# A change to a kernel

A Trainium2 kernel in raw Bass. Each change is traced through the code before it is run; then its result is given, and at the end why.

## The inputs

From the reference program:

~~~python
D_MODEL = 1024
BATCH = 1
SEQ = 256
DEPTH = 1
D_CONV = D_MODEL // 2
CONV_WIDTH = 31
N_RNN_HEADS = 4
RNN_HEAD_DIM = 128
D_RNN = N_RNN_HEADS * RNN_HEAD_DIM
RNN_CHUNK = 64
N_ATT_HEADS = 8
D_LATENT = 128
ATT_HEAD_DIM = 64
D_ATT = N_ATT_HEADS * ATT_HEAD_DIM
N_IDX_HEADS = 4
IDX_HEAD_DIM = 64
TOPK_MAX = 256
Q_BLOCK = 128
N_BUCKETS = 32
MAX_EXACT = N_BUCKETS // 2
MAX_DISTANCE = 128
N_EXPERTS = 32
TOPK_EXPERTS = 4
D_EXPERT = 256
D_SHARED = 256
ROUTE_SCALE = 2.5
MOE_BLOCK = 128
N_BRANCH = 3
DEEPNORM_ALPHA = (2 * DEPTH) ** 0.25
DEEPNORM_BETA = (8 * DEPTH) ** -0.25
LN_EPS = 1e-5
SPLITS = (2 * D_CONV,
          D_RNN, D_RNN, D_RNN, D_RNN,
          N_ATT_HEADS * D_LATENT, D_LATENT,
          N_IDX_HEADS * IDX_HEAD_DIM, IDX_HEAD_DIM, N_IDX_HEADS,
          N_BRANCH * D_MODEL)
N_IN = sum(SPLITS)
kernel_name = "hybrid_conv_hgrn2_dsa_moe_deepnorm"
_drawn_inputs = setup_inputs
def setup_inputs(seed: int = 0) -> dict:
    key = jax.random.key(seed)
    ks = jax.random.split(key, 32)
    f32 = jnp.float32
    def nrm(k, shape, scale):
        return jax.random.normal(k, shape, f32) * scale
    L, D, B = DEPTH, D_MODEL, DEEPNORM_BETA
    return {
        "x": nrm(ks[0], (BATCH, SEQ, D), 1.0),
        "ln_in_g": 1.0 + nrm(ks[1], (D,), 0.05),
        "ln_in_b": nrm(ks[2], (D,), 0.02),
        "w_in": nrm(ks[3], (L, D, N_IN), D ** -0.5),
        "b_in": nrm(ks[4], (L, N_IN), 0.02),
        "conv_dw": nrm(ks[5], (L, CONV_WIDTH, D_CONV), CONV_WIDTH ** -0.5),
        "conv_b": nrm(ks[6], (L, D_CONV), 0.02),
        "conv_ln_g": 1.0 + nrm(ks[7], (L, D_CONV), 0.05),
        "conv_ln_b": nrm(ks[8], (L, D_CONV), 0.02),
        "w_conv_proj": nrm(ks[9], (L, D_CONV, D), B * D_CONV ** -0.5),
        "hgrn_gamma": nrm(ks[10], (L, D_RNN), 0.5),
        "hgrn_norm_g": 1.0 + nrm(ks[11], (L, D_RNN), 0.05),
        "w_rnn_proj": nrm(ks[12], (L, D_RNN, D), B * D_RNN ** -0.5),
        "kv_norm_g": 1.0 + nrm(ks[13], (L, D_LATENT), 0.05),
        "w_uv": nrm(ks[14], (L, N_ATT_HEADS, D_LATENT, ATT_HEAD_DIM), B * D_LATENT ** -0.5),
        "w_att_proj": nrm(ks[15], (L, D_ATT, D), B * D_ATT ** -0.5),
        "rel_bias": nrm(ks[16], (N_BUCKETS, N_ATT_HEADS), 0.5),
        "w_out": nrm(ks[17], (L, D, D), B * D ** -0.5),
        "ln_mix_g": 1.0 + nrm(ks[18], (L, D), 0.05),
        "ln_mix_b": nrm(ks[19], (L, D), 0.02),
        "router_w": nrm(ks[20], (L, D, N_EXPERTS), D ** -0.5),
        "router_b": nrm(ks[21], (L, N_EXPERTS), 0.01),
        "w_expert_gu": nrm(ks[22], (L, N_EXPERTS, D, 2 * D_EXPERT), D ** -0.5),
        "w_expert_dn": nrm(ks[23], (L, N_EXPERTS, D_EXPERT, D), B * D_EXPERT ** -0.5),
        "w_shared_gu": nrm(ks[24], (L, D, 2 * D_SHARED), D ** -0.5),
        "w_shared_dn": nrm(ks[25], (L, D_SHARED, D), B * D_SHARED ** -0.5),
        "ln_ffn_g": 1.0 + nrm(ks[26], (L, D), 0.05),
        "ln_ffn_b": nrm(ks[27], (L, D), 0.02),
    }
def setup_inputs(seed=0):
    import zlib
    import numpy as np
    out = dict(_drawn_inputs(seed))
    spreads = {}
    factors = {'conv_b': 2.786,
     'conv_ln_b': 5.554,
     'hgrn_norm_g': 3.3,
     'kv_norm_g': 8.0,
     'ln_ffn_b': 3.12}
    for name, (base, spread) in spreads.items():
        noise = np.random.default_rng([zlib.crc32(name.encode()), seed]).standard_normal(out[name].shape)
        drawn = base * np.exp(spread * noise) if base else spread * noise
        out[name] = __import__('jax').numpy.asarray(drawn.astype(out[name].dtype))
    for name, factor in factors.items():
        out[name] = (out[name] * factor).astype(out[name].dtype)
    return out
~~~

## The kernel

This version passes the check below. Parts that the changes do not touch are left out, as marked.

~~~python
import math
from contextlib import ExitStack
# ... lines 3 to 8 stand in the diff
ACT = mybir.ActivationFunctionType
AX = mybir.AxisListType
P = 128
D = 1024
SEQ = 256
TB = SEQ // P
KD = D // P
# ... lines 16 to 25 left out
NE = 32
TOPE = 4
F_E = 256
ROUTE_SCALE = 2.5
ALPHA = 2.0 ** 0.25
EPS = 1e-5
CAP = 64
NPAIR = NE // 2
# ... lines 34 to 37 left out
SLOT = 4096
# ... lines 39 to 42 left out
POOL_F = 22912
HALVES = [1, 2, 4, 8, 16, 32, 64]
def build(nc, x, ln_in_g, ln_in_b, w_in, b_in, conv_dw, conv_b, conv_ln_g, conv_ln_b, w_conv_proj,
          hgrn_gamma, hgrn_norm_g, w_rnn_proj, kv_norm_g, w_uv, w_att_proj, rel_bias, w_out,
          ln_mix_g, ln_mix_b, router_w, router_b, w_expert_gu, w_expert_dn, w_shared_gu,
          w_shared_dn, ln_ffn_g, ln_ffn_b, c_f32, c_level, c_onehot, out):
# ... lines 49 to 51 left out
    with ctx:
        def sb(name, shape, dt=F32):
            return ctx.enter_context(nc.sbuf_tensor(name, shape, dt))
        def sem(name):
            return ctx.enter_context(nc.semaphore(name))
        ring = sb("ring", [P, WSLOTS * SLOT])
        h = sb("h", [P, TB, D])
        hT = sb("hT", [P, KD, SEQ])
        consts = sb("consts", [P, 7, P])
        level_mask = sb("level_mask", [P, 8, P], U8)
        params = sb("params", [P, P])
# ... lines 63 to 69 stand in the diff
        def part(n):
            used[0] += n
            assert used[0] <= POOL_F, used
            return pool[:, used[0] - n:used[0]]
        gb_conv = part(2 * D + 160)
        gb = gb_conv[:, 0:2 * D].rearrange("p (a d) -> p a d", a=2)
# ... lines 76 to 82 left out
        merged = aq_merged.rearrange("p (m t) -> p m t", m=KD)
# ... lines 84 to 105 left out
        fz, cum, ls, kT, qT, sgT = (part(1024) for _ in range(6))
# ... lines 107 to 111 left out
        wi = part(8).rearrange("p (b h) -> p b h", b=TB)
        dw = part(4 * TAPS).rearrange("p (c k) -> p c k", c=4)
        def hd(t, i):
# ... lines 115 to 121 stand in the diff
            assert at + n <= end, (region, at, n, end)
            regions[region][0] += n
            v = pool[:, at:at + n]
            if len(shape) == 2:
                return v.rearrange("p (a b) -> p a b", a=shape[0])
# ... lines 127 to 142 stand in the diff
        sel = mpart("biases", TB, NE)
        gate = mpart("biases", TB, NE)
        rank_in = mpart("biases", TB, NE)
        top8 = mpart("biases", TB, 8)
# ... lines 147 to 153 stand in the diff
        def banks(a, n=1):
            return ps[:, a:a + n, :].rearrange("p b n -> p (b n)")
        s_x = [sem("x_block0_loaded"), sem("x_block1_loaded")]; s_gb = sem("ln_in_params_loaded"); s_par = sem("param_rows_loaded"); s_rp = sem("other_small_params_loaded")
        s_con = sem("consts_loaded"); s_lm = sem("level_masks_loaded")
        s_w = [sem(f"weights_in_slot{i}") for i in range(WSLOTS + 3)]
        s_h = sem("h_ready"); s_hTp = sem("hT_in_psum"); s_hT = [sem("hT_block0_ready"), sem("hT_block1_ready")]
# ... lines 160 to 185 left out
        s_mg = sem("merged_ready"); s_rs = sem("mix_residual_ready")
        s_gb2 = sem("ln_mix_params_loaded"); s_gb3 = sem("ln_ffn_params_loaded")
# ... lines 188 to 198 stand in the diff
        q_v = sem("vector_order"); q_a = sem("scalar_order"); q_g = sem("gpsimd_order")
        def strip(w, c0, n=512):
# ... lines 201 to 204 left out
        for c0, last in ((0, 7), (512, 7), (COL_AQ, 9), (COL_AQ + 512, 11), (COL_RF, 13), (COL_RQ, 15),
                         (COL_RI, 17), (COL_RG, 19)):
            stream.append((strip(w_in2, c0), KD, 512))
            free_at.append(last)
        BRANCH = [(2, w_att_proj), (0, w_conv_proj), (1, w_rnn_proj)]
        T_BR = [19, 27, 35]
        for (g, w), t0 in zip(BRANCH, T_BR):
            stream.append((w[0].rearrange("(k p) n -> p k n", p=P), 4, D))
            free_at.append(t0 + 8)
            for half in range(2):
                stream.append((strip(w_in2, COL_GATE + g * D + half * 512), KD, 512))
# ... lines 216 to 219 left out
        for half in range(2):
# ... lines 221 to 251 left out
        B_RQ, B_RF, B_RG, B_AQ = COL_RQ // P, COL_RF // P, COL_RG // P, COL_AQ // P
        B_GATE, B_CB, B_CG, B_CLB, B_GAM, B_NG, B_QI, B_KI = 32, 56, 60, 64, 68, 72, 76, 78
# ... lines 254 to 258 left out
        ssq, crs = small[:, 12:14], small[:, 14:16]
# ... lines 260 to 268 left out
        def _(sp):
# ... lines 270 to 279 left out
            def load_item(i, q, j):
                s, _ = pair_item(0, q, j)
# ... lines 282 to 287 left out
            def load_pair(i, q):
                for j in range(3):
                    sp.wait_ge(s_dn if j == 2 else s_gu, i * 3 + (q - 2))
# ... lines 291 to 315 left out
            with sp.If(over(sp)):
                sp.wait_ge(s_dn, NPAIR)
                def load(e):
                    after_first(sp, o_dn, e, e)
                    sp.dma_start(wslot(0).rearrange("p (k n) -> p k n", k=KD), gu_d[e]).then_inc(o_w, 16)
                    sp.dma_start(wslot(1)[:, 0:2 * D].rearrange("p (f n) -> p f n", f=2), dn_d[e]).then_inc(o_w, 16)
# ... lines 322 to 324 left out
            for b in range(TB):
                sp.wait_ge(s_y, b + 1)
# ... lines 327 to 329 left out
        def _(pool_e):
            def rows(ap, n):
                return ap.rearrange("(a n) -> a n", a=1).to_broadcast((P, n))
            powers = [0]
            def power(t):
                powers[0] += 1
                pool_e.wait_ge(s_pin, powers[0])
                pool_e.tensor_tensor(t, t, minus_half.to_broadcast((P, t.shape[1])), ALU.pow).then_inc(s_pout, 1)
            pool_e.dma_start(dw_rows[0:TAPS, :], conv_dw[0]).then_inc(s_rp, 16)
            pool_e.dma_start(relb[0:NBUCKET, :], rel_bias).then_inc(s_rp, 16)
            pool_e.dma_start(buckets[0:NBUCKET, :], c_onehot).then_inc(s_rp, 16)
            pool_e.dma_start(row_bias[:, 0:128], rows(b_in[0, COL_IDX:COL_IDX + 128], 128)).then_inc(s_rp, 16)
            pool_e.dma_start(row_bias[:, 128:132], rows(b_in[0, COL_GATE - 4:COL_GATE], 4)).then_inc(s_rp, 16)
            pool_e.dma_start(ri_bias, rows(b_in[0, COL_RI:COL_RI + 512], 512)).then_inc(s_rp, 16)
            pool_e.dma_start(kvg, rows(kv_norm_g[0], 128)).then_inc(s_rp, 16)
            pool_e.memset(minus_half, -0.5).then_inc(q_g, 1)
# ... lines 346 to 356 stand in the diff
            pool_e.wait_ge(s_relu, 2)
            pool_e.dma_start(wuv, w_uv[0].rearrange("h c v -> c h v")).then_inc(s_uvl, 16)
            power(crs)
            power(rrs)
            pool_e.wait_ge(s_ot, 1)
            pool_e.dma_start(rw, router_w[0].rearrange("(k p) e -> p k e", p=P)).then_inc(s_ro, 16)
            pool_e.dma_start(rb, rows(router_b[0], NE)).then_inc(s_ro, 16)
            pool_e.wait_ge(s_turn, T_BR[1] + KD)
            for i, a in enumerate((ln_mix_g, ln_mix_b)):
                pool_e.dma_start(gb[:, i, :], rows(a[0], D)).then_inc(s_gb2, 16)
            pool_e.wait_ge(s_mg, 8)
            pool_e.iota(iota_c, [[1, CAP]], base=0, channel_multiplier=0,
# ... lines 369 to 375 stand in the diff
                power(rstd[:, b:b + 1])
        @block.scalar
        def _(act):
            q = [0]
            def link(ins):
# ... lines 381 to 391 stand in the diff
            act.wait_ge(s_prT, 1)
# ... lines 393 to 399 stand in the diff
            act.wait_ge(s_lbv, 2)
            nc.scalar.activation(lb_a, lb_a, ACT.Ln)
            link(nc.scalar.activation(lb_ln, lb, ACT.Ln, bias=1.0, scale=-1.0))
            act.sem_inc(s_lba, 1)
            def evac(t, outs, sem_out):
                act.wait_ge(s_turn, t + 1)
                for n, (dst, bias) in enumerate(outs):
                    ins = nc.scalar.activation(dst, banks(t % 2)[:, n * SEQ:(n + 1) * SEQ], ACT.Identity, bias=bias)
                    ins.then_inc(sem_out, 1)
                done[sem_out] = done.get(sem_out, 0) + len(outs)
                act.wait_ge(sem_out, done[sem_out])
                act.sem_inc(s_free[t % 2], 1)
            done = {}
            evac(1, [(qiT[:, 0, :], col(B_QI)), (qiT[:, 1, :], col(B_QI + 1))], s_qk)
            evac(2, [(kiT, col(B_KI))], s_qk)
            def conv_gate(c):
# ... lines 416 to 419 left out
                nc.scalar.activation(gate_tmp[:, c % 2, :], banks(t % 2)[:, SEQ:2 * SEQ], ACT.Sigmoid,
                                     bias=col(4 + c)).then_inc(s_sig, 1)
            conv_gate(0)
            act.wait_ge(s_cTp, 1)
            nc.scalar.copy(cT, banks(5)[:, 0:SEQ]).then_inc(s_cT, 1)
# ... lines 425 to 451 left out
            nc.scalar.activation(cum, cum, ACT.Ln, bias=1.0).then_inc(s_ha, 1)
# ... lines 453 to 460 left out
            nc.scalar.activation(fz, fz, ACT.Ln, bias=1.0).then_inc(s_ha, 1)
            evac(14, [(hd(qT, 2 + z), col(B_RQ + 2 + z)) for z in range(2)], s_rq)
            for n, bk in enumerate((2, 6, 2)):
                act.wait_ge(s_pTp, n + 1)
                nc.scalar.copy(probsT[:, n].rearrange("p h t -> p (h t)"), banks(bk, 2)).then_inc(s_pT, 1)
# ... lines 466 to 471 left out
            for i in range(2):
                t = 17 + i
                act.wait_ge(s_turn, t + 1)
                for z in range(2):
                    ins = nc.scalar.activation(hd(sgT, 2 * i + z), banks(t % 2)[:, z * SEQ:(z + 1) * SEQ], ACT.Sigmoid,
                                               bias=col(B_RG + 2 * i + z))
# ... lines 478 to 481 left out
            nc.scalar.copy(aT.rearrange("p c t -> p (c t)"), banks(6, 2)).then_inc(s_aT, 1)
            def branch_gate(br, m):
# ... lines 484 to 490 left out
                nc.scalar.activation(gate_tmp[:, n % 2, :], banks(t % 2)[:, 0:SEQ], ACT.Tanh, scale=0.5,
                                     bias=col(B_GATE + 8 * BRANCH[br][0] + m)).then_inc(s_sig, 1)
# ... lines 493 to 497 left out
            for m in range(KD):
# ... lines 499 to 501 left out
                if m == 6:
                    act.wait_ge(s_cn, 1)
                    for c in range(4):
                        ins = nc.scalar.activation(conv[:, c, :], conv[:, c, :], ACT.Silu, bias=col(B_CLB + c), scale=col(B_CG + c))
                    ins.then_inc(s_cT2, 1)
            for m in range(KD):
                branch_gate(1, m)
                if m == 0:
                    act.wait_ge(s_on, 1)
# ... lines 511 to 517 stand in the diff
            nc.scalar.activation(silu_s.rearrange("p f t -> p (f t)"), banks(T_SH % 2), ACT.Silu).then_inc(s_ssl, 1)
            act.wait_ge(s_ssl, 1)
            act.sem_inc(s_free[T_SH % 2], 1)
            act.wait_ge(s_xp, 1)
            nc.scalar.copy(xT.rearrange("p k s -> p (k s)"), banks(0, 2)).then_inc(s_xc, 1)
            def pair(i, q, last=False):
                p = i * 3 + q
                act.wait_ge(s_gu, p + 1)
                if not (isinstance(p, int) and p == 0):
                    act.wait_ge(s_hid, p)
                nc.scalar.activation(silu_e, banks(2)[:, 0:F_E], ACT.Silu).then_inc(s_sl, 1)
                if not last:
                    act.wait_ge(s_xp, p + 2)
                    nc.scalar.copy(xT.rearrange("p k s -> p (k s)"), banks(0, 2)).then_inc(s_xc, 1)
# ... lines 532 to 538 stand in the diff
                for q in range(3):
                    pair(i, q)
            pair(NPAIR // 3, 0, last=True)
            with act.If(over(act)):
                def over_silu(e):
                    act.wait_ge(o_up, e + 1)
                    after_first(act, o_h, e, e)
                    nc.scalar.activation(silu_s.rearrange("p f t -> p (f t)"), banks(0), ACT.Silu).then_inc(o_sl, 1)
# ... lines 547 to 550 left out
        def _(dve):
            q = [0]
            V = nc.vector
            def step(ins):
                q[0] += 1
                ins.then_inc(q_v, 1)
            def sync():
                dve.wait_ge(q_v, q[0])
            def link(ins):
                step(ins)
                sync()
            def ask_rsqrt(dst, src, scale=1.0, eps=EPS):
                rs[0] += 1
                V.tensor_scalar(dst, src, scale, eps, ALU.mult, ALU.add).then_inc(s_pin, 1)
            def rsqrt(dst, src, scale=1.0):
                ask_rsqrt(dst, src, scale)
                dve.wait_ge(s_pout, rs[0])
            rs = [0]
            def layer_norm(t, i, done, eps=EPS, stats_done=False, gb_ready=None):
                if not stats_done:
                    for half in range(2):
                        step(V.bn_stats(stats[:, 2 * i + half, :], t[:, half * 512:(half + 1) * 512]))
                sync()
                link(V.bn_aggr(mv[:, i, :], stats[:, 2 * i:2 * i + 2, :].rearrange("p a s -> p (a s)")))
                ask_rsqrt(rstd[:, i:i + 1], mv[:, i, 1:2], eps=eps)
                if gb_ready:
                    dve.wait_ge(*gb_ready)
                link(V.scalar_tensor_tensor(t, t, mv[:, i, 0:1], gb[:, 0, :], ALU.subtract, ALU.mult))
                dve.wait_ge(s_pout, rs[0])
                V.scalar_tensor_tensor(t, t, rstd[:, i:i + 1], gb[:, 1, :], ALU.mult, ALU.add).then_inc(done, 1)
            for b in range(TB):
                dve.wait_ge(s_x[b], 16)
                layer_norm(h[:, b, :], b, s_h, gb_ready=(s_gb, 32))
            dve.wait_ge(s_h, 2)
            step(V.memset(u_pad[:, :, 0:TAPS - 1], 0.0))
            dve.wait_ge(s_hTp, 2)
            V.tensor_copy(hT[:, 4:8, P:SEQ], banks(5).rearrange("p (k t) -> p k t", k=4)).then_inc(s_hT[1], 1)
            dve.wait_ge(s_pr, 1)
            link(V.tensor_scalar(params[:, B_GATE:B_GATE + 24], params[:, B_GATE:B_GATE + 24], 0.5, None, ALU.mult))
            link(V.tensor_tensor(lb, params[:, B_GAM:B_GAM + 4], params[:, B_GAM:B_GAM + 4], ALU.subtract))
# ... lines 591 to 594 left out
            link(V.tensor_tensor(lb, lb, lb, ALU.subtract))
# ... lines 596 to 599 left out
            link(V.tensor_tensor(lb_a, lb_a, lb, ALU.add))
            dve.wait_ge(s_turn, 1)
            dve.wait_ge(s_rp, 16 * 7)
            for b in range(TB):
                step(V.tensor_tensor(c_tok_major[:, b, :], banks(0)[:, 256 * b:256 * b + 128], row_bias[:, 0:128], ALU.add))
# ... lines 605 to 616 left out
            def conv_in(c):
                t = 3 + c
                dve.wait_ge(s_sig, c + 1)
                V.scalar_tensor_tensor(u_pad[:, c, TAPS - 1:UW], banks(t % 2)[:, 0:SEQ], col(c),
                                       gate_tmp[:, c % 2, :], ALU.add, ALU.mult).then_inc(s_u, 1)
# ... lines 622 to 684 left out
            V.tensor_tensor(cum, ls, fz, ALU.subtract).then_inc(s_hp, 1)
# ... lines 686 to 700 left out
            for b in range(TB):
                t = 15 + b
                dve.wait_ge(s_turn, t + 1)
                V.tensor_tensor(v_tok[:, b, :], banks(t % 2), ri_bias, ALU.add).then_inc(s_rv, 1)
# ... lines 705 to 739 left out
            def merge(br, m):
# ... lines 741 to 744 left out
                if br == 0:
                    V.scalar_tensor_tensor(merged[:, m, :], gate_tmp[:, n % 2, :], 1.0, y, ALU.add, ALU.mult).then_inc(s_mg, 1)
                    dve.wait_ge(s_mg, n + 1)
                    dve.sem_inc(s_free[t % 2], 1)
                else:
                    link(V.scalar_tensor_tensor(gate_tmp[:, n % 2, :], gate_tmp[:, n % 2, :], 1.0, y, ALU.add, ALU.mult))
                    dve.sem_inc(s_free[t % 2], 1)
                    V.tensor_tensor(merged[:, m, :], merged[:, m, :], gate_tmp[:, n % 2, :], ALU.add).then_inc(s_mg, 1)
# ... lines 753 to 763 left out
            for m in range(KD):
# ... lines 765 to 769 left out
                if m == 1:
                    dve.wait_ge(s_mean, 1)
                    V.tensor_tensor(conv, conv, over_blocks(banks(7)[:, 0:SEQ]), ALU.subtract).then_inc(s_cen, 1)
                    dve.wait_ge(s_cen, 1)
                    V.tensor_tensor(conv_sq, conv, conv, ALU.mult).then_inc(s_sqr, 1)
                if m == 3:
                    dve.wait_ge(s_var, 1)
                    rsqrt(crs, banks(7)[:, SEQ:SEQ + TB])
                    diagonals(cvs[:, 0:SEQ], crs, TB).then_inc(s_cdg, 1)
# ... lines 779 to 783 left out
            for m in range(KD):
# ... lines 785 to 789 left out
                if m == 4:
                    dve.wait_ge(s_rsp, 1)
                    link(V.tensor_tensor(ls, banks(4, 2), sgT, ALU.mult))
                    for i in range(4):
                        ins = V.scalar_tensor_tensor(oT_rnn[:, i, :], banks(6, 2)[:, i * SEQ:(i + 1) * SEQ],
                                                     col(B_NG + i), hd(ls, i), ALU.mult, ALU.mult)
                        if i < 3:
                            step(ins)
# ... lines 798 to 800 left out
            for b in range(TB):
                for half in range(2):
# ... lines 803 to 806 left out
                    V.scalar_tensor_tensor(hh, hh, 2 * ALPHA, banks(t % 2), ALU.mult, ALU.add).then_inc(s_rs, 1)
                    dve.wait_ge(s_rs, n + 1)
                    dve.sem_inc(s_free[t % 2], 1)
                    step(V.bn_stats(stats[:, 2 * b + half, :], hh))
# ... lines 811 to 816 stand in the diff
            link(V.tensor_copy(scores.rearrange("p b e -> p (b e)"), banks(4)[:, 0:2 * NE]))
            link(V.tensor_tensor(biased, scores, rb.rearrange("p (o e) -> p o e", o=1).to_broadcast((P, TB, NE)), ALU.add))
            for b in range(TB):
                step(V.max(top8[:, b, :], biased[:, b, :]))
            sync()
            link(V.memset(top8[:, :, TOPE:8], -BANNED))
            for b in range(TB):
                step(V.match_replace(biased[:, b, :], top8[:, b, :], biased[:, b, :], TAKEN))
# ... lines 825 to 828 left out
            link(V.tensor_reduce(wsum, gate, AX.X, ALU.add))
# ... lines 830 to 832 left out
            link(V.tensor_scalar(rank_in, sel, -1000.0, 1000.0, ALU.mult, ALU.add))
            dve.wait_ge(s_rk, 1)
            link(V.tensor_tensor(rank_in, rank_in, banks(3)[:, 0:2 * NE].rearrange("p (b e) -> p b e", b=TB), ALU.add))
            def find_slots(n, e0, q_n):
                full = (P, 2, CAP)
# ... lines 838 to 840 left out
                for b in range(TB):
                    V.tensor_tensor(so[:, b], rank_in[:, b, experts].rearrange("p (e o) -> p e o", o=1).to_broadcast(full),
                                    iota_c.rearrange("p (o c) -> p o c", o=1).to_broadcast(full), ALU.is_equal).then_inc(s_Sf, 1)
                dve.wait_ge(s_Sf, n * 2 + 2)
# ... lines 845 to 852 left out
            V.tensor_tensor(hid_s.rearrange("p f t -> p (f t)"), silu_s.rearrange("p f t -> p (f t)"), banks((T_SH + 1) % 2),
                            ALU.mult).then_inc(s_sh, 1)
            link(V.tensor_scalar(g_over, rank_in, float(CAP), None, ALU.is_ge))
            link(V.tensor_tensor(g_over, g_over, gate, ALU.mult))
            def pair(i, q_, last=False):
                p = i * 3 + q_
                if not last:
                    if not (isinstance(p, int) and p < 2):
                        dve.wait_ge(s_htp, p - 1)
                    find_slots(p + 1, i * 6 + (2 * q_ + 2), (q_ + 1) % 3)
                dve.wait_ge(s_sl, p + 1)
# ... lines 864 to 873 stand in the diff
                for q_ in range(3):
                    pair(i, q_)
            pair(NPAIR // 3, 0, last=True)
            for b in range(TB):
                for half in range(2):
                    dve.wait_ge(s_add, NPAIR + 2 * b + half)
                    hh = h[:, b, half * 512:(half + 1) * 512]
                    V.scalar_tensor_tensor(hh, hh, ALPHA, banks(4 + 2 * b + half), ALU.mult, ALU.add).then_inc(s_acc, 1)
            with dve.If(over(dve)):
                dve.wait_ge(s_acc, 2 * TB)
                with dve.Fori(0, NE) as e:
                    dve.wait_ge(o_sl, e + 1)
                    V.tensor_tensor(hid_s.rearrange("p f t -> p (f t)"), silu_s.rearrange("p f t -> p (f t)"), banks(1),
                                    ALU.mult).then_inc(o_h, 1)
                    dve.wait_ge(o_dn, e + 1)
                    for b in range(TB):
                        V.scalar_tensor_tensor(h[:, b, :], banks(4 + 2 * b, 2), g_over[:, b, bass.ds(e, 1)], h[:, b, :],
                                               ALU.mult, ALU.add).then_inc(o_acc, 1)
                    dve.wait_ge(o_acc, e * 2 + 2)
            dve.wait_ge(s_acc, 2 * TB)
            dve.wait_ge(s_gb3, 32)
            for b in range(TB):
                layer_norm(h[:, b, :], b, s_y)
        @block.tensor
        def _(pe):
            T = nc.tensor
            turns_on = [0, 0]
            def start_turn(t):
# ... lines 902 to 904 left out
            def transpose_h(ready, done, b):
                pe.wait_ge(ready, b + 1)
                for k in range(KD):
                    ins = T.transpose(banks(2 + 2 * b, 2)[:, k * P:(k + 1) * P], h[:, b, k * P:(k + 1) * P], ident)
                ins.then_inc(done, 1)
            def feat(dst, w, c0, m=P, src=hT, nk=KD):
                for k in range(nk):
                    ins = T.matmul(dst, w[:, k, c0:c0 + m], src[:, k, :], start=(k == 0), stop=(k == nk - 1))
                return ins
            def tokm(dst, w, c0, n, b, src=hT, nk=KD):
                for k in range(nk):
                    ins = T.matmul(dst, src[:, k, b * P:(b + 1) * P], w[:, k, c0:c0 + n], start=(k == 0), stop=(k == nk - 1))
# ... lines 917 to 923 left out
            T.matmul(banks(6)[0:NH_A, 128:512], relb[0:NBUCKET, :], buckets[0:NBUCKET, :], start=True, stop=True).then_inc(s_prT, 1)
# ... lines 925 to 929 left out
            for b in range(TB):
                pe.wait_ge(s_hT[b], 1 + b)
# ... lines 932 to 1043 left out
            def branch(br, m, src):
# ... lines 1045 to 1052 left out
                feat(banks(t % 2)[:, SEQ:2 * SEQ], slot(item, 4, D), m * P, src=src, nk=4).then_inc(s_turn, 1)
# ... lines 1054 to 1056 left out
            for m in range(KD):
# ... lines 1058 to 1071 left out
                if m == 4:
                    pe.wait_ge(s_cdg, 1)
                    T.matmul(banks(7)[:, SEQ:2 * SEQ], ones, cvs[:, 0:SEQ], start=True, stop=True).then_inc(s_csp, 1)
# ... lines 1075 to 1100 left out
            for b in range(TB):
                for half in range(2):
# ... lines 1103 to 1105 left out
                    tokm(banks(t % 2), slot(I_OUT + half, KD, 512), 0, 512, b, src=merged).then_inc(s_turn, 1)
# ... lines 1107 to 1121 left out
            pe.wait_ge(s_h2T[0], 1)
            shared_up(0, 0)
            transpose_h(s_h2, s_h2Tp, 1)
            pe.wait_ge(s_ro, 32)
            pe.wait_ge(s_h2T[1], 2)
# ... lines 1127 to 1129 left out
            for b in range(TB):
                ins = T.transpose(banks(4)[:, b * NE:(b + 1) * NE], scores_T[0:NE, b * P:(b + 1) * P], consts[0:NE, 0, 0:NE])
# ... lines 1132 to 1134 left out
            T.matmul(banks(3)[:, 0:NE], before, sel[:, 0, :], start=True, stop=True)
            T.matmul(banks(3)[:, NE:2 * NE], ones, sel[:, 0, :], start=True, stop=False)
            T.matmul(banks(3)[:, NE:2 * NE], before, sel[:, 1, :], start=False, stop=True)
            for b in range(TB):
                ins = T.matmul(banks(3)[:, 64:64 + NE], ones, sel[:, b, :], start=(b == 0), stop=(b == 1))
            ins.then_inc(s_rk, 1)
            shared_up(1, 1)
# ... lines 1142 to 1155 stand in the diff
                    ins.then_inc(s_add, 1)
            def pair(i, q, last=False):
                p = i * 3 + q
                first = isinstance(p, int) and p == 0
                for e in range(2):
                    s, v = pair_item(i, q, e)
# ... lines 1162 to 1168 stand in the diff
                        ins = T.matmul(banks(2)[e * CAP:(e + 1) * CAP, :], xT[:, k, e * CAP:(e + 1) * CAP], w[:, k, :],
                                       start=(k == 0), stop=(k == KD - 1))
                ins.then_inc(s_gu, 1)
# ... lines 1172 to 1206 stand in the diff
            for b in range(TB):
                for half in range(2):
                    for f in range(2):
                        ins = T.matmul(banks(4 + 2 * b + half), hid_s[:, f, b * P:(b + 1) * P],
# ... lines 1211 to 1213 left out
                pair(0, q)
            with pe.Fori(1, NPAIR // 3) as i:
# ... lines 1216 to 1222 stand in the diff
                wg = wslot(0).rearrange("p (k n) -> p k n", k=KD)
                wd = wslot(1)[:, 0:2 * D].rearrange("p (f n) -> p f n", f=2)
                def over_expert(e):
# ... lines 1226 to 1232 left out
                    for b in range(TB):
                        for half in range(2):
                            ins = tokm(banks(4 + 2 * b + half), wd, half * 512, 512, b, src=hid_s, nk=2)
# ... lines 1236 to 1239 left out
_INS = ["x", "ln_in_g", "ln_in_b", "w_in", "b_in", "conv_dw", "conv_b", "conv_ln_g", "conv_ln_b", "w_conv_proj",
        "hgrn_gamma", "hgrn_norm_g", "w_rnn_proj", "kv_norm_g", "w_uv", "w_att_proj", "rel_bias", "w_out",
        "ln_mix_g", "ln_mix_b", "router_w", "router_b", "w_expert_gu", "w_expert_dn", "w_shared_gu",
        "w_shared_dn", "ln_ffn_g", "ln_ffn_b"]
# ... lines 1244 to 1269 left out
~~~

## The check

Each version is built for the chip and then run in the instruction-level simulator with its race detector on. The run must end, and the outputs must be finite and agree with the reference within bounds. A version can fail by a data race, a semaphore race, a deadlock, NaN or inf, wrong values, a read of memory that it has not written, or a refusal by the build. The simulator fills memory that was never written with NaN and refuses most reads of bytes that still belong to an earlier tile.

## Change 1, to the kernel above

~~~diff
--- before.py
+++ after.py
@@ -3,6 +3,7 @@
 import concourse.bass as bass
 from concourse import mybir
 F32 = mybir.dt.float32
+BF16 = mybir.dt.bfloat16
 I32 = mybir.dt.int32
 U8 = mybir.dt.uint8
 ALU = mybir.AluOpType
@@ -63,7 +64,7 @@
         stats = sb("stats", [P, 4, 6])
         mv = sb("mv", [P, 4, 2])
         rstd = sb("rstd", [P, 4])
-        small = sb("small", [P, 72])
+        small = sb("small", [P, 75])
         ident, ones, before, can, never, mean_w, mean_o = (consts[:, i, :] for i in range(7))
         pool = sb("pool", [P, POOL_F])
         used = [0]
@@ -115,7 +116,8 @@
             return t[:, i * SEQ:(i + 1) * SEQ]
         EXTRA = 6048
         extra_slots = [pool[:, EXTRA + SLOT * i:EXTRA + SLOT * (i + 1)] for i in range(3)]
-        regions = {"late": [2208, EXTRA], "early": [EXTRA + 3 * SLOT, 21408], "biases": [21920, POOL_F]}
+        regions = {"merged": [2208, 4256], "attention": [4256, EXTRA], "early": [EXTRA + 3 * SLOT, 21408],
+                   "biases": [21920, POOL_F], "gain_bias": [0, 2208]}
         def mpart(region, *shape):
             n = math.prod(shape)
             at, end = regions[region]
@@ -127,16 +129,25 @@
             if len(shape) == 3:
                 return v.rearrange("p (a b c) -> p a b c", a=shape[0], b=shape[1])
             return v
-        xT = mpart("late", KD, 2 * CAP)
-        yo = mpart("late", D)
-        hid_s = mpart("late", 2, SEQ)
-        silu_s = mpart("late", 2, SEQ)
+        xT = mpart("merged", KD, 2 * CAP)
+        split = xT.rearrange("p k s -> p (k s)")
+        yo = mpart("merged", D)
+        silu_s = yo[:, 0:2 * SEQ].rearrange("p (f t) -> p f t", f=2)
+        hid_s = yo[:, 2 * SEQ:4 * SEQ].rearrange("p (f t) -> p f t", f=2)
         rw = mpart("early", KD, NE)
-        slot_of = [mpart("early", TB, 2 * CAP) for _ in range(3)]
+        slot_of = [mpart("early", TB, CAP).rearrange("p b c -> p (b c)").bitcast(BF16).rearrange("p (b s) -> p b s", b=TB)
+                   for _ in range(3)]
         slot_gate = [mpart("early", TB, 2 * CAP) for _ in range(3)]
         hid = mpart("early", F_E)
         silu_e = mpart("early", F_E)
-        hg = [mpart(region, 2 * F_E) for region in ("late", "early", "biases")]
+        hidT = [mpart(region, F_E) for region in ("attention", "early", "biases")]
+        token_of = [mpart(region, P).bitcast(BF16) for region in ("attention", "early", "biases")]
+        h_terms = [[mpart(region, D // 2).bitcast(BF16) for region in regions3]
+                   for regions3 in (("attention", "attention", "early"), ("gain_bias",) * 3)]
+        yo_terms = [[t.bitcast(BF16) for t in halves] for halves in (
+            (mpart("gain_bias", D // 4), mpart("gain_bias", D // 4)),
+            (mpart("attention", D // 4), level_mask[:, :, :].rearrange("p n t -> p (n t)")),
+            (consts[:, 2:4, :].rearrange("p a t -> p (a t)"), consts[:, 4:6, :].rearrange("p a t -> p (a t)")))]
         scores = mpart("biases", TB, NE)
         scores_T = silu_e
         biased = mpart("biases", TB, NE)
@@ -147,7 +158,9 @@
         wsum = mpart("biases", TB)
         rb = mpart("biases", NE)
         cmax = mpart("biases", 1)
-        iota_c = mpart("late", CAP)
+        iota_c = mpart("biases", CAP)
+        ident_b = mpart("biases", P // 2).bitcast(BF16)
+        slot_g = small[:, 72:75]
         g_over = mpart("early", TB, NE)
         count = sb("count", [1, 1], I32)
         ps = ctx.enter_context(nc.psum_tensor("ps", [P, 8, 512], F32))
@@ -188,11 +201,14 @@
         s_h2 = sem("h2_ready"); s_h2Tp = sem("h2T_in_psum"); s_h2T = [sem("h2T_block0_ready"), sem("h2T_block1_ready")]
         s_ro = sem("router_loaded"); s_rl = sem("router_logits_ready"); s_rsg = sem("router_scores_ready"); s_rst = sem("router_scores_token_major")
         s_sel = sem("selection_ready"); s_rk = sem("ranks_ready"); s_cnt = sem("count_ready")
+        s_h2c = sem("h2_first_terms_ready"); s_h2r = sem("h2_rest_ready"); s_h2m = sem("h2_second_terms_ready")
+        s_h3 = sem("h2_terms_ready")
         s_ssl = sem("shared_silu_ready"); s_sh = sem("shared_hidden_ready"); s_sdn = sem("shared_down_ready")
         s_S = sem("slots_ready"); s_xp = sem("xT_in_psum"); s_xc = sem("xT_ready"); s_gu = sem("expert_up_ready")
         s_sl = sem("expert_silu_ready"); s_hid = sem("expert_hidden_ready"); s_htp = sem("hidden_and_gates_in_psum")
-        s_hg = sem("hidden_and_gates_ready"); s_dn = sem("expert_down_ready"); s_yo = sem("expert_out_ready")
-        s_add = sem("expert_out_added"); s_Sf = sem("slots_found"); s_acc = sem("residual_ready")
+        s_hg = sem("hiddenT_ready"); s_tk = sem("token_of_ready"); s_sg = sem("slot_gates_ready"); s_dn = sem("expert_down_ready"); s_yo = sem("expert_out_ready")
+        s_add = sem("expert_out_added"); s_y1 = sem("out_first_term_ready"); s_y2 = sem("out_rest_ready")
+        s_y3 = sem("out_second_term_ready"); s_Sf = sem("slots_found"); s_acc = sem("residual_ready")
         o_w = sem("over_weights_loaded"); o_up = sem("over_up_ready"); o_sl = sem("over_silu_ready")
         o_h = sem("over_hidden_ready"); o_dn = sem("over_down_ready"); o_acc = sem("over_added")
         s_y = sem("out_ready"); s_out = sem("out_stored")
@@ -346,11 +362,11 @@
             pool_e.wait_ge(q_g, 1)
             for b in range(TB):
                 power(rstd[:, b:b + 1])
+            power(crs)
             pool_e.wait_ge(s_bd, 1)
             pool_e.dma_start(bias_ap, bdist[0:NH_A, :]).then_inc(s_bdd, 16)
             pool_e.wait_ge(s_bdd, 16)
             pool_e.dma_start(dist_bias, bass.AP(bias_by_dist, 0, [[1, P], [NDIST, NH_A], [1, SEQ]])).then_inc(s_T, 16)
-            power(crs)
             pool_e.dma_start(kT.rearrange("p (n t) -> p n t", n=8), c_level).then_inc(s_lm, 16)
             pool_e.wait_ge(s_lm, 16)
             pool_e.tensor_copy(level_mask[:, :, :].rearrange("p n t -> p (n t)"), kT).then_inc(q_g, 1)
@@ -369,7 +385,7 @@
                         allow_small_or_imprecise_dtypes=True).then_inc(q_g, 1)
             for b in range(TB):
                 power(rstd[:, b:b + 1])
-            pool_e.wait_ge(s_h2, TB)
+            pool_e.wait_ge(s_xp, NPAIR)
             for i, a in enumerate((ln_ffn_g, ln_ffn_b)):
                 pool_e.dma_start(gb[:, i, :], rows(a[0], D)).then_inc(s_gb3, 16)
             for b in range(TB):
@@ -381,11 +397,12 @@
                 q[0] += 1
                 ins.then_inc(q_a, 1)
                 act.wait_ge(q_a, q[0])
-            def hT_out(ready, done):
-                act.wait_ge(ready, 1)
-                nc.scalar.copy(hT[:, :, 0:P], banks(2, 2).rearrange("p (k t) -> p k t", k=KD)).then_inc(done[0], 1)
-                act.wait_ge(ready, 2)
-                nc.scalar.copy(hT[:, 0:4, P:SEQ], banks(4).rearrange("p (k t) -> p k t", k=4)).then_inc(done[1], 1)
+            def hT_out(ready, done, b):
+                act.wait_ge(ready, b + 1)
+                if b == 0:
+                    nc.scalar.copy(hT[:, :, 0:P], banks(2, 2).rearrange("p (k t) -> p k t", k=KD)).then_inc(done[0], 1)
+                else:
+                    nc.scalar.copy(hT[:, 0:4, P:SEQ], banks(4).rearrange("p (k t) -> p k t", k=4)).then_inc(done[1], 1)
             for i, a in enumerate((ln_in_g, ln_in_b)):
                 act.dma_start(gb[:, i, :], a.rearrange("(a n) -> a n", a=1).to_broadcast((P, D))).then_inc(s_gb, 16)
             act.dma_start(consts[:, :, :], c_f32).then_inc(s_con, 16)
@@ -393,7 +410,8 @@
             nc.scalar.copy(params[:, 0:79], banks(6)[:, 0:79]).then_inc(s_pr, 1)
             nc.scalar.copy(dw.rearrange("p c k -> p (c k)"), banks(7)[:, 0:4 * TAPS]).then_inc(s_pr, 1)
             nc.scalar.copy(bdist[0:NH_A, :], banks(6)[0:NH_A, 128:512]).then_inc(s_bd, 1)
-            hT_out(s_hTp, s_hT)
+            for b in range(TB):
+                hT_out(s_hTp, s_hT, b)
             act.wait_ge(s_pr, 2)
             act.wait_ge(s_lbv, 1)
             nc.scalar.activation(lb, lb, ACT.Exp).then_inc(s_lba, 1)
@@ -511,7 +529,12 @@
                     nc.scalar.activation(fz, banks(6, 2), ACT.Square).then_inc(s_osq, 1)
             for m in range(KD):
                 branch_gate(2, m)
-            hT_out(s_h2Tp, s_h2T)
+            for b in range(TB):
+                hT_out(s_h2Tp, s_h2T, b)
+                nc.scalar.copy(h_terms[b][0], h[:, b, :]).then_inc(s_h2c, 1)
+            for b in range(TB):
+                act.wait_ge(s_h2r, b + 1)
+                nc.scalar.copy(h_terms[b][1], split).then_inc(s_h2m, 1)
             act.wait_ge(s_rl, 1)
             nc.scalar.activation(scores_T[0:NE, :], banks(2)[0:NE, 0:SEQ], ACT.Sigmoid).then_inc(s_rsg, 1)
             act.wait_ge(s_turn, T_SH + 1)
@@ -532,7 +555,17 @@
                 act.wait_ge(s_htp, p + 1)
                 if not (isinstance(p, int) and p < 3):
                     act.wait_ge(s_add, p - 2)
-                nc.scalar.copy(hg[q], banks(3)).then_inc(s_hg, 1)
+                nc.scalar.copy(hidT[q], banks(3)[:, 0:F_E]).then_inc(s_hg, 1)
+                nc.scalar.copy(token_of[q], banks(3)[:, F_E:2 * F_E]).then_inc(s_tk, 1)
+                act.wait_ge(s_dn, p + 1)
+                if not (isinstance(p, int) and p == 0):
+                    act.wait_ge(s_add, p)
+                act.wait_ge(s_sg, p + 1)
+                for half in range(2):
+                    nc.scalar.activation(yo_terms[0][half], banks(half), ACT.Copy, scale=slot_g[:, q:q + 1]).then_inc(s_y1, 1)
+                for half in range(2):
+                    act.wait_ge(s_y2, p * 2 + (half + 1))
+                    nc.scalar.copy(yo_terms[1][half], yo[:, half * 512:(half + 1) * 512]).then_inc(s_y3, 1)
             for q in range(3):
                 pair(0, q)
             with act.Fori(1, NPAIR // 3) as i:
@@ -811,6 +844,13 @@
                 layer_norm(h[:, b, :], b, s_h2, eps=4 * EPS, stats_done=True, gb_ready=(s_gb2, 32))
             dve.wait_ge(s_h2Tp, 2)
             V.tensor_copy(hT[:, 4:8, P:SEQ], banks(5).rearrange("p (k t) -> p k t", k=4)).then_inc(s_h2T[1], 1)
+            for b in range(TB):
+                dve.wait_ge(s_h2c, b + 1)
+                V.tensor_tensor(split, h[:, b, :], h_terms[b][0], ALU.subtract).then_inc(s_h2r, 1)
+                dve.wait_ge(s_h2m, b + 1)
+                V.tensor_tensor(h_terms[b][2], split, h_terms[b][1], ALU.subtract).then_inc(s_h3, 1)
+                dve.wait_ge(s_h3, b + 1)
+            step(V.tensor_copy(ident_b, ident))
             dve.wait_ge(s_rst, 1)
             dve.wait_ge(s_ro, 32)
             dve.wait_ge(q_g, 3)
@@ -864,10 +904,18 @@
                 if not (isinstance(p, int) and p == 0):
                     dve.wait_ge(s_htp, p)
                 V.tensor_tensor(hid, silu_e, banks(2)[:, F_E:2 * F_E], ALU.mult).then_inc(s_hid, 1)
-                dve.wait_ge(s_dn, p + 1)
-                if not (isinstance(p, int) and p == 0):
-                    dve.wait_ge(s_add, p)
-                V.tensor_copy(yo, banks(0, 2)).then_inc(s_yo, 1)
+                dve.wait_ge(s_hg, p + 1)
+                dve.wait_ge(s_tk, p + 1)
+                V.tensor_copy(slot_g[:, q_:q_ + 1], banks(2)[:, 0:1]).then_inc(s_sg, 1)
+                dve.wait_ge(s_sg, p + 1)
+                for half in range(2):
+                    dve.wait_ge(s_y1, p * 2 + (half + 1))
+                    V.scalar_tensor_tensor(yo[:, half * 512:(half + 1) * 512], banks(half), slot_g[:, q_:q_ + 1],
+                                           yo_terms[0][half], ALU.mult, ALU.subtract).then_inc(s_y2, 1)
+                for half in range(2):
+                    dve.wait_ge(s_y3, p * 2 + (half + 1))
+                    V.tensor_tensor(yo_terms[2][half], yo[:, half * 512:(half + 1) * 512], yo_terms[1][half],
+                                    ALU.subtract).then_inc(s_yo, 1)
             for q_ in range(3):
                 pair(0, q_)
             with dve.Fori(1, NPAIR // 3) as i:
@@ -1142,14 +1190,16 @@
             def gather(q):
                 for k in range(KD):
                     for b in range(TB):
-                        ins = T.matmul(banks(0, 2)[:, k * P:(k + 1) * P], h[:, b, k * P:(k + 1) * P], slot_of[q][:, b, :],
-                                       start=(b == 0), stop=(b == 1))
+                        for n in range(3):
+                            ins = T.matmul(banks(0, 2)[:, k * P:(k + 1) * P], h_terms[b][n][:, k * P:(k + 1) * P],
+                                           slot_of[q][:, b, :], start=(b == 0 and n == 0), stop=(b == 1 and n == 2))
                 ins.then_inc(s_xp, 1)
             def add_out(q, last=False):
                 for b in range(TB):
                     for half in range(2):
-                        ins = T.matmul(banks(4 + 2 * b + half), hg[q][:, F_E + b * P:F_E + (b + 1) * P],
-                                       yo[:, half * 512:(half + 1) * 512], start=False, stop=last)
+                        for n in range(3):
+                            ins = T.matmul(banks(4 + 2 * b + half), token_of[q][:, b * P:(b + 1) * P],
+                                           yo_terms[n][half], start=False, stop=(last and n == 2))
                         if last:
                             ins.then_inc(s_add, 1)
                 if not last:
@@ -1162,7 +1212,7 @@
                     pe.wait_ge(s_w[s], v)
                 pe.wait_ge(s_xc, p + 1)
                 if not first:
-                    pe.wait_ge(s_hid, p)
+                    pe.wait_ge(s_sg, p)
                 for k in range(KD):
                     for e in range(2):
                         w = wslot(PAIR_SLOTS[q][e]).rearrange("p (k n) -> p k n", k=KD)
@@ -1172,35 +1222,37 @@
                 if not last:
                     pe.wait_ge(s_S, p * 2 + 4)
                     if not first:
-                        pe.wait_ge(s_yo, p)
+                        pe.wait_ge(s_y2, p * 2)
                     gather((q + 1) % 3)
                 pe.wait_ge(s_hid, p + 1)
                 if not first:
                     pe.wait_ge(s_hg, p)
+                    pe.wait_ge(s_tk, p)
                 for f in range(2):
                     T.transpose(banks(3)[:, f * P:(f + 1) * P], hid[:, f * P:(f + 1) * P], ident)
                 for b in range(TB):
-                    ins = T.transpose(banks(3)[:, F_E + b * P:F_E + (b + 1) * P], slot_gate[q][:, b, :], ident)
+                    T.matmul(banks(3)[:, F_E + b * P:F_E + (b + 1) * P], slot_of[q][:, b, :], ident_b, start=True, stop=True)
+                for b in range(TB):
+                    ins = T.matmul(banks(2)[:, 0:1], slot_gate[q][:, b, :], ones[:, 0:1], start=(b == 0), stop=(b == 1))
                 ins.then_inc(s_htp, 1)
                 if not first:
-                    pe.wait_ge(s_yo, p)
+                    pe.wait_ge(s_yo, p * 2)
                     add_out((q + 2) % 3)
                 s, v = pair_item(i, q, 2)
                 pe.wait_ge(s_w[s], v)
                 pe.wait_ge(s_hg, p + 1)
-                if last:
-                    pe.wait_ge(s_yo, p)
-                else:
+                if not last:
                     pe.wait_ge(s_xc, p + 2)
                 w = wslot(s).rearrange("p (e f n) -> p e f n", e=2, f=2)
                 for half in range(2):
                     for f in range(2):
                         for e in range(2):
-                            ins = T.matmul(banks(half)[e * CAP:(e + 1) * CAP, :], hg[q][:, f * P + e * CAP:f * P + (e + 1) * CAP],
+                            ins = T.matmul(banks(half)[e * CAP:(e + 1) * CAP, :], hidT[q][:, f * P + e * CAP:f * P + (e + 1) * CAP],
                                            w[:, e, f, half * 512:(half + 1) * 512], start=(f == 0), stop=(f == 1))
                 ins.then_inc(s_dn, 1)
             pe.wait_ge(s_S, 2)
             pe.wait_ge(s_sh, 1)
+            pe.wait_ge(s_h3, TB)
             gather(0)
             arrived(pe, I_SDN)
             w_sdn = slot(I_SDN, 2, D)
@@ -1216,7 +1268,7 @@
                 for q in range(3):
                     pair(i, q)
             pair(NPAIR // 3, 0, last=True)
-            pe.wait_ge(s_yo, NPAIR)
+            pe.wait_ge(s_yo, 2 * NPAIR)
             add_out(0, last=True)
             with pe.If(over(pe)):
                 pe.wait_ge(s_acc, 2 * TB)
~~~

### Trace

1. Hunks in order.
- BF16 is named, and `small` grows to 75 columns.
- The pool regions are re-cut into merged, attention, early, biases and gain_bias. New tiles are `split`, bf16 `slot_of`, `hidT`, `token_of`, `h_terms`, `yo_terms`, `ident_b` and `slot_g`; `silu_s` and `hid_s` now lie on `yo`; `iota_c` moves.
- New semaphores are s_h2c, s_h2r, s_h2m, s_h3, s_tk, s_sg, s_y1, s_y2 and s_y3.
- GpSimd: `power(crs)` moves earlier, and the ln_ffn load waits on `s_xp` instead of `s_h2`.
- Scalar: `hT_out` goes per block, h terms are made, and out terms come from banks 0/1.
- Vector: residual terms, `slot_g` from bank 2, and `yo` by halves.
- PE: three-term gather and add_out, bf16 token transpose as a matmul, gates into bank 2 column 0, new waits.

2. Space, in fp32 columns.
- merged: 1024 + 1024 = 2048, exactly 4256 - 2208.
- attention: 256 + 128 + 512 + 512 + 256 = 1664 of 1792.
- early: rw 256, slot_of 384, slot_gate 768, hid 256, silu_e 256, hidT 256, token_of 128, h term 512, g_over 64, giving 2880 of 3072.
- biases: 256 + 128 + 320 + 16 + 2 + 32 + 1 + 64 + 64 = 883 of 992.
- gain_bias: 3 x 512 + 2 x 256 = 2048 of 2208.
Every assert in `mpart` holds. `level_mask` gives 1024 bytes, or 512 bf16; two `consts` planes give 256 fp32, or 512 bf16. These match a half of 512.

3. Operand legality. The gather is bf16 by bf16, add_out is bf16 by bf16, and the token transpose is `slot_of` by `ident_b`, bf16 by bf16. The gate matmul is fp32 by fp32 with output `[128, 1]`. The vector instruction `scalar_tensor_tensor(yo..., banks(half), slot_g, yo_terms[0])` has one PSUM tensor input, the limit the Trainium skill gives in "PSUM — Partial Sum Buffer". All PSUM outputs are fp32.

4. Does moving `power(crs)` ahead of `wait_ge(s_bd, 1)` misorder or block? It stays the third power. Its request is in left-out vector lines after the `s_rp` wait, and all seven `s_rp` DMAs precede it on the GpSimd queue. No printed line makes that request wait on the bias DMA. The exact request line is left out.

5. h terms. Block 0 goes to attention, block 1 to pool 0..1536, which is on `gb`. Could Scalar overwrite ln_mix while the norm reads it? The copy of block 1 follows `hT_out(..., 1)`, which waits `s_h2Tp` 2; PE gets there through `wait_ge(ready, b + 1)` on `s_h2`, so both norms are complete. For `split`: Vector writes (s_h2r), Scalar reads (s_h2m), Vector subtracts (s_h3) and waits `s_h3` b+1 before rewriting. PE waits `s_h3` 2 before gather(0). The chain is closed.

6. Pair loop semaphores, p=0. PE up-matmuls, then gather(1), `s_hid` 1, bank 3 and bank 2 column 0, `s_htp` 1. Scalar copies hidT and token_of (s_hg, s_tk = 1). Vector waits both and copies `slot_g` (s_sg 1). PE down needs `s_hg` 1 and `s_xc` 2; Scalar made that copy earlier in the pair, so `s_dn` 1 arrives. Then s_y1 1,2; s_y2 1,2; s_y3 1,2; s_yo 1,2.
p=1: PE waits `s_sg` 1, `s_y2` 2, `s_yo` 2, then add_out(0) gives `s_add` 1. Scalar's `wait_ge(s_add, 1)` is reached after that.
p=7 uses `s_yo` 14 and `s_add` 7. p=15 skips the gather and waits `s_yo` 30; the tail waits `s_yo` 32. The final adds take `s_add` from 15 to 19, matching `NPAIR + 2 * b + half`. No cycle appears.

7. Bank 2: does the gate matmul overwrite live up-projection results? It follows `s_hid` p+1, and `hid` is computed after `s_sl`, so both reads are over. The next up-projection waits `s_sg` p. Banks 0 and 1: Scalar reads one half, Vector reads a half only after its `s_y1`; the next gather waits `s_y2` 2p, which follows both. Bank 3 is guarded by `s_hg` and `s_tk`.

8. `silu_s`/`hid_s` on `yo`: the first `yo` write needs `s_y1`, hence `s_dn` 1, which PE issues after the shared down matmuls. PE matmuls complete in program order, as the Trainium skill says in "TensorE: Matmul & The Clock Gate". `consts` planes 2 to 5 are rewritten only in the pair loop, after the `before` matmuls behind `s_rk`.

9. The ln_ffn load. `gb_conv = part(2 * D + 160)` is the first part, so `gb` is pool 0..2048: gain 0..1024, bias 1024..2048. In gain_bias, `h_terms[1]` takes 0..512, 512..1024 and 1024..1536; then `mpart("gain_bias", D // 4)` twice gives `yo_terms[0]` 1536..1792 and 1792..2048. So the bias row's upper half is exactly `yo_terms[0]`.
The only gate is `pool_e.wait_ge(s_xp, NPAIR)`. Increments of `s_xp` are gather(0) plus one in each of p=0..14, 16 in all, so the wait opens after the gather inside pair 14. That frees `h_terms[1]`. Does it free `yo_terms[0]`?

10. After that gather, still in pair 14, PE waits `s_yo` 28 and runs add_out for pair 13, reading `yo_terms[0]`. Scalar in pair 14 then writes it under `s_y1`, Vector reads it, and PE reads it in pair 15. Scalar writes it again for pair 15, and the final `add_out(0, last=True)` reads it after `s_yo` 32. None of these waits on `s_gb3`; only Vector does, `dve.wait_ge(s_gb3, 32)`, after everything. The GpSimd queue holds no wait on `s_add`, `s_yo` or `s_acc` before the DMA. The DMA write to 1536..2048 is therefore unordered with those reads and writes. Depending on which lands last, an expert's term or the bias can be damaged.

11. Other places. `slot_of` and `slot_gate` are reused three pairs on, behind `s_htp` p-1. `yo_terms` rewrites wait `s_add` p. `ident_b` is issued before the vector work that leads to `s_hid` 1, and later `sync` waits cover it. The inside of `find_slots` is partly left out, so the bf16 slot values are not traced further.

12. Weighing. The build totals fit and the counts close without a cycle. The overlap of the ln_ffn bias DMA with `yo_terms[0]` exists on every schedule, since nothing orders the two sides. It is met before any output comparison. The forecast is a data race on pool columns 1536..2048 around pairs 14 and 15.

Verdict before the run: it fails with a data race (chance of passing: 4 in 100).

### Result

The version failed with a data race.

~~~text
RaceCondition: Single-core race (core 0)
WRITE(pool) without proper synchronization with prior op READ(pool) which is PE instruction #2289, but this WRITE is only synchronized with PE instructions through #2276. The current op is SDMA packets on SWDGE queue 0 (qPoolDynamic) engines 0,1,2,3,4,5,6,7,8,9,10,11,12,13,14,15 (#16 on engine 0).
Prior Instruction I-3578 :  PE Matmult out=[dt.float32@ps_set+3072:[[4096, 128], [1, 512]]] in=[dt.bfloat16@pool_set+3072:[[45824, 128], [1, 512]], dt.bfloat16@pool_set+41152:[[45824, 128], [1, 128]]] start_tensor_calc=False stop_tensor_calc=False tile_size=(128, 128) tile_position=(0, 0) 
Current Instruction I-289 :  PL DMACopy out=[dt.float32@pool_set+1024:[[22912, 128], [1, 1024]]] in=[dt.float32@in_ln_ffn_b_set:[[0, 128], [1, 1024]]] queue=qPoolDynamic mode=Copy oob_is_err=True cce_op=AluOpType.bypass single_packet=False ant_dge_precooked=False  update:S[ln_ffn_params_loaded]+=16
~~~

## Trying a fix

Steps 9 and 10 found it: prior PE #2289 reads `yo_terms[0][0]` (bf16 3072, column 1536) in pair 13's `add_out`; current DMA I-289 writes from column 1024, ordered only through #2276. `wait_ge(s_xp, NPAIR)` opens early; the load must follow the final `add_out`.

~~~diff
--- before.py
+++ after.py
@@ -386,5 +386,5 @@
             for b in range(TB):
                 power(rstd[:, b:b + 1])
-            pool_e.wait_ge(s_xp, NPAIR)
+            pool_e.wait_ge(s_add, NPAIR + 2 * TB - 1)
             for i, a in enumerate((ln_ffn_g, ln_ffn_b)):
                 pool_e.dma_start(gb[:, i, :], rows(a[0], D)).then_inc(s_gb3, 16)
~~~

`s_add` reaches 15 in pairs 1 to 15 and 19 after the four final increments, so the wait for 19 follows every read of `yo_terms[0]`; `s_yo` 32 and the earlier gathers order the other accesses. No PE, Scalar or Vector wait before that point needs `s_gb3`, so no cycle appears. The space is unchanged. The remaining risk is a value or tail fault that the race hid, which seems small. Chance of passing: 88 in 100.

The patched version passed the check.

The run confirms, in the simulator only and not on a chip, that waiting for `s_add` 19 removes the race and brings no deadlock. The patch cures the fault and keeps the rest of the change. Only the bias row needs the later wait: the gain row, columns 0 to 1023, lies on no `yo_terms` tile and could still start at `s_xp` 16, but now waits too.

## Why change 1 failed

The deciding rule, from the code and the message, is that a DMA that reloads a buffer must be ordered after the last earlier access to every byte it writes. In the original kernel `wait_ge(s_h2, TB)` sufficed because no pair-loop tile lay on `gb`. A chip is exposed too: nothing orders the bias DMA against Scalar's writes of `yo_terms[0]` for pairs 14 and 15 or PE's reads of it for pairs 13 to 15, so an output term or the bias can be overwritten.

The trace in hindsight. The forecast was right, and by the real cause. Steps 9 and 10 decided it, and both hold.

One step is loose. Step 5 says "Block 0 goes to attention", but only two of its three terms do; `h_terms[0][2]` is in early. The chain it closes is unaffected.

Recounted and correct: totals 2048, 1664, 2880, 883 and 2048; `s_xp` 16; `s_add` 15 to 19. Step 4 rested on the left-out `crs` request, and step 11 on the partly left-out `find_slots`. The patched version keeps both, and it passed, which settles them for the simulator.

To carry over. When scratch tiles are laid over a buffer that a later DMA reloads, list every tile on the DMA's destination columns and check that the DMA is ordered after the last use of each, not only of the tiles its wait was chosen for.
